# A change to a kernel

A Trainium2 kernel in raw Bass. Each change is traced through the code before it is run; then its result is given, and at the end why.

## The inputs

From the reference program:

~~~python
D_MODEL = 2048
BATCH = 1
SEQ = 256
DEPTH = 1
D_MIX = D_MODEL
D_RWKV = D_MIX // 2
RWKV_HEAD = 64
RWKV_HEADS = D_RWKV // RWKV_HEAD
D_POOL = D_MIX - D_RWKV
POOL_WINDOWS = (2, 4, 8, 16)
N_POOL_GROUPS = len(POOL_WINDOWS)
POOL_GROUP = D_POOL // N_POOL_GROUPS
DECAY_LORA = max(32, int(round(1.8 * D_RWKV ** 0.5 / 32)) * 32)
AAA_LORA = max(32, int(round(1.8 * D_RWKV ** 0.5 / 32)) * 32)
GATE_LORA = max(32, int(round(0.6 * D_RWKV ** 0.8 / 32)) * 32)
RWKV_SPLITS = (D_RWKV, 2 * D_RWKV, 3 * D_RWKV, 3 * D_RWKV + DECAY_LORA, 3 * D_RWKV + DECAY_LORA + AAA_LORA)
N_RWKV_COLS = 3 * D_RWKV + DECAY_LORA + AAA_LORA + GATE_LORA
D_IN = N_RWKV_COLS + D_POOL
D_FF = ((8 * D_MODEL // 3 + 255) // 256) * 256
CONV_WIDTH = 3
N_MOD = 6
RMS_EPS = 1e-6
GN_EPS = 64e-5
L2_EPS = 1e-12
ROPE_THETA = 500000.0
NORM_EPS = 1e-6
BLOCK = 128
MAX_POS_OFFSET = 1024
MLA_HEADS = D_MODEL // 128
MLA_NOPE = 128
MLA_ROPE = 64
MLA_V = 128
MLA_QK = MLA_NOPE + MLA_ROPE
def setup_inputs(seed=0):
    out = dict(first_inputs(seed))
    for name, value in second_inputs(seed + 1).items():
        if name != "x":
            out[name + "_2"] = value
    return out
def setup_inputs(seed=0):
    import zlib
    import numpy as np
    out = dict(_drawn_inputs(seed))
    spreads = {}
    factors = {'b_ada': 3.097,
     'w2': 2.704,
     'a0': 4.572,
     'ln_x_w': 4.393,
     'ln_x_b': 8.0,
     'pool_b': 8.0,
     'conv_b': 8.0,
     'g_pre_2': 4.044,
     'g_post_2': 5.399,
     'g_kv_2': 8.0}
    for name, (base, spread) in spreads.items():
        noise = np.random.default_rng([zlib.crc32(name.encode()), seed]).standard_normal(out[name].shape)
        drawn = base * np.exp(spread * noise) if base else spread * noise
        out[name] = jnp.asarray(drawn.astype(out[name].dtype))
    for name, factor in factors.items():
        out[name] = (out[name] * factor).astype(out[name].dtype)
    return out
~~~

## The kernel

This version passes the check below. Parts that the changes do not touch are left out, as marked.

~~~python
from contextlib import ExitStack
import concourse.bass as bass
from concourse import mybir
F32 = mybir.dt.float32
F32R = mybir.dt.float32r
I32 = mybir.dt.int32
ACT = mybir.ActivationFunctionType
ALU = mybir.AluOpType
AX = mybir.AxisListType
P = 128
T = 256
D = 2048
DT = D // P
RT = 8
CH = 64
DECAY = 0.6065306597126334
KB = 1024
BASE = 16512
C_ONES, C_ID, C_BLK, C_MU, C_LOW, C_LOWT, C_INVC = 0, 128, 256, 384, 640, 1408, 2176
C_WKV = 2240
# ... lines 21 to 33 left out
    def up(self, name, k=1):
        self.n[name] = self.n.get(name, 0) + k
        return self.n[name]
    def at(self, name):
        return self.n.get(name, 0)
# ... lines 39 to 42 left out
    first = len(keys)
    keys += [("w_out", k) for k in range(16)]
    for i in range(12):
        up = [("up", i, k) for k in range(8)] if i < 11 else []
# ... lines 47 to 89 left out
def program(nc, xT_in, consts, att_consts, params, pos, w_ada, w_in, w2, a2, g2, pool_w, w_out, w_up, w_down,
            w_ada2, w_in2, w_kvb, w_mla, w_dil, w_o, out):
    ctx = ExitStack()
    with ctx:
        ctx.enter_context(nc.sbuf_tensor("arena", [P, (229344 - 16512) // 4 - 8], F32))
        def at(name, kb, shape, dt=F32):
            return nc.alloc_sbuf_tensor_at(name, shape, dt, offset=BASE + int(kb * KB))
        def sem(name):
            return ctx.enter_context(nc.semaphore(name))
        def sems(name, n):
            return [sem(f"{name}{k}") for k in range(n)]
        W0 = 96
# ... lines 102 to 108 left out
        con = at("con", 80, [P, C_WKV])
        par = at("par", 89, [P, N_PAR])
        mod = at("mod", 92.5, [P, 9 * DT])
        cact = at("cact", 93.25, [P, 32])
        small = at("small", 93.5, [P, 64])
        eps = at("eps", 93.75, [P, 4])
        pc = at("pc", 94, [P, RT, 4])
        gs = at("gs", 94.25, [P, DT])
        post = at("post", 94.75, [P, T], I32)
        ACTS = at("acts", W0, [P, DT, 2, T], F32R)
        AH, AL = ACTS[:, :, 0, :], ACTS[:, :, 1, :]
        rkv = at("rkv", W0 + 32, [P, 24, T])
# ... lines 121 to 127 stand in the diff
        g2b = at("g2b", W0 + 104, [P, 1024])
        pwt = at("pwt", W0 + 96, [P, 4, 2, T])
# ... lines 130 to 134 left out
        dsh = at("dsh", W0 + 110.25, [P, T])
        pa = [at(f"pa{b}", W0 + 104 + 1.125 * b, [P, 272]) for b in range(2)]
# ... lines 137 to 148 stand in the diff
        X = at("X", 64, [P, 2, RT, CH])
# ... lines 150 to 159 stand in the diff
        rstd = at("rstd", W0 + 88, [P, T])
# ... lines 161 to 170 left out
        HH = [at(f"hid_high{b}", W0 + place, [P, 4, T], F32R) for b, place in enumerate((32, 88))]
        HL = [at(f"hid_low{b}", W0 + place, [P, 4, T], F32R) for b, place in enumerate((36, 92))]
# ... lines 173 to 179 left out
        prod_e = at("prod_e", W0 + 86, [P, 512])
# ... lines 181 to 188 stand in the diff
        BL = at("mix_low", W0 + 40, [P, 8, T], F32R)
# ... lines 190 to 223 left out
        bank = [ctx.enter_context(nc.psum_tensor(f"bank{b}", [P, 512], F32)) for b in range(8)]
        def cc(start, n=P):
            return con[:, start:start + n]
        def flat(t):
            return t[:, :, :].rearrange("p a b -> p (a b)")
        def pr(name, k=0, n=1):
            return par[:, PAR[name][0] + k:PAR[name][0] + k + n]
        inputs_landed = sem("inputs_landed")
        extra_landed = sem("extra_landed")
# ... lines 233 to 241 left out
        x_full = sem("x_full")
        x_free = {b: sem(f"x_free{b}") for b in (4, 5, 7)}
# ... lines 244 to 249 left out
        ada_full = sem("ada_full")
        ada_free = sem("ada_free")
# ... lines 252 to 256 left out
        act_to_dve = sem("act_to_dve")
        dve_to_act = sem("dve_to_act")
        act_to_pe = sem("act_to_pe")
        gate_pool = sem("gate_pool")
        dve_to_pe = sem("dve_to_pe")
        k_full = sem("k_full")
        k_free = sems("k_free", 7)
        gate_pe = sem("gate_pe")
        gate_sp = sem("gate_sp")
        out_landed = sem("out_landed")
        h_ready = sem("h_ready")
        sq_done = sem("sq_done")
        sums_ready = sem("sums_ready")
        out_ready = sem("out_ready")
# ... lines 271 to 276 stand in the diff
        FIRST_TURNS = ((1, 7), (0, 16 + 3))
# ... lines 278 to 282 left out
        K_BANK, NK = (0, 1, 2, 3, 4, 5, 7), 7
        uses, use_of = [], {}
# ... lines 285 to 295 stand in the diff
            for k in range(2):
# ... lines 297 to 304 left out
            for n in LEVELS[1:]:
                for hb in range(2):
                    use(tt, "T1", n, hb)
                for hb in range(2):
# ... lines 309 to 314 stand in the diff
                for hb in range(2):
                    use(tt, "Z", c, hb)
# ... lines 317 to 489 left out
        def _(pool):
# ... lines 491 to 493 left out
            def after(ins):
                ins.then_inc(pool_seq, 1)
                pool.wait_ge(pool_seq, B.up("pool_seq"))
            def quarters(k, acc, prod, first):
                for q in range(4):
                    pool.wait_ge(f_landed[k % 2], 16 * (k // 2 + 1))
                    w = (AE if k < 4 * N_FIRST else AF)[k % 2][:, :].rearrange("p (j n) -> p j n", j=4)
                    for j in range(4):
                        col = cact[:, first + 4 * q + j:first + 4 * q + j + 1]
                        if q == j == 0:
                            ins = pool.tensor_scalar(acc[:, :], w[:, j, :], col, None, ALU.mult)
                        else:
                            after(pool.tensor_scalar(prod[:, :], w[:, j, :], col, None, ALU.mult))
                            ins = pool.tensor_tensor(acc[:, :], prod[:, :], acc[:, :], ALU.add)
# ... lines 508 to 510 left out
                    ins.then_inc(f_free, 1)
                    pool.wait_ge(f_free, k)
                pool.memset(small[:, 56:57], 0.0).then_inc(ada_sums, 1)
            def summed(o, src, n, first=0):
                for j in range(n):
# ... lines 516 to 518 left out
                    elif j:
                        after(pool.tensor_tensor(o[:, :], o[:, :], src[:, first + j, :], ALU.add))
# ... lines 521 to 526 stand in the diff
            for turn in range(11):
                if turn >= 2:
                    pool.wait_ge(ada_full, N_EARLY + 1 + turn - 1)
# ... lines 530 to 560 left out
        def _(pe):
            B = Book()
            def x_bank(b):
                pe.wait_ge(x_free[b], B.up(f"x_free{b}"))
                return bank[b]
            def x_done(mm):
                mm.then_inc(x_full, 1)
                B.up("x_full")
# ... lines 569 to 576 left out
            def mod_piece():
                t, q = divmod(B.up("piece") - 1, 5)
                if q == 4:
                    pe.wait_ge(row_done, t + 1)
                    for m in range(4):
                        mm = pe.matmul(bank[6][:, m:m + 1], ROW[home(t)][:, m * P:m * P + P], small[:, 39:40],
                                       start=True, stop=True)
                    mm.then_inc(ada_full, 1)
                    return
                if q == 0:
                    pe.wait_ge(ada_free, B.up("ada_free"))
                pe.wait_ge(a_landed[q], 16 * (t + 1))
                for j in range(4):
                    mm = pe.matmul(bank[6][32 * j:32 * j + 32, :], CB[home(t)][:, 4 * q + j, :],
                                   AD[q][:, 512 * j:512 * j + 512], start=q == 0, stop=q == 3, skip_group_check=True)
                mm.then_inc(a_free, 1)
# ... lines 593 to 694 left out
            for j in range(RT):
                o = x_bank(XB[n % 3])
                js = slice(j * P, j * P + P)
# ... lines 698 to 700 left out
            for j in range(0, RT, 2):
                o = x_bank(XB[n % 3])
                for m in range(2):
                    js = slice((j + m) * P, (j + m) * P + P)
                    pe.matmul(o[:, m * T:m * T + T], g2a[:, js], tg[:, :], start=True, stop=False)
                    mm = pe.matmul(o[:, m * T:m * T + T], g2b[0:32, js], tg2[0:32, :], start=False, stop=True)
                x_done(mm)
# ... lines 708 to 726 stand in the diff
                pe.wait_ge(x_free[b], B.at(f"x_free{b}") + 1)
            def k_bank(*key):
                n = use_of[key]
                if n >= NK:
                    pe.wait_ge(k_free[n % NK], n // NK)
                return bank[K_BANK[n % NK]]
            def k_done(mm):
                mm.then_inc(k_full, 1)
            def in_sbuf(*key):
                n = use_of[key]
                pe.wait_ge(k_free[n % NK], n // NK + 1)
# ... lines 738 to 777 stand in the diff
                cts = [slice(tt * P + CH * c, tt * P + CH * c + CH) for c in range(2)]
                o = [k_bank(tt, "M1", hb) for hb in range(2)]
# ... lines 780 to 786 left out
                def products(name, lhs):
                    for k in range(2):
                        o = [k_bank(tt, name, hb, k) for hb in range(2)]
                        for q in range(4):
                            j = 4 * k + q
                            for n, (hb, c) in enumerate(((0, 0), (1, 1), (0, 1), (1, 0))):
                                oq = o[hb][half[c], P * q:P * q + P].rearrange("p (m n) -> p m n", m=2)
                                mm = pe.matmul(oq, lhs[half[hb], j, cts[c]], AR[half[hb], j, tt, :, half[c]],
# ... lines 795 to 802 stand in the diff
                        for q in range(4):
# ... lines 804 to 814 left out
                for lv, n in enumerate(LEVELS[1:]):
# ... lines 816 to 825 left out
                    for hb in range(2):
# ... lines 827 to 829 left out
                                   lambda j, c: T1[half[c], hb, j, :])
# ... lines 831 to 836 stand in the diff
                    for k in range(2):
# ... lines 838 to 845 left out
                for c in range(2):
                    n = 2 * tt + c
                    rows, old = half[c], S[n % 2]
# ... lines 849 to 857 left out
                    for j in range(RT):
                        for hb in range(2):
                            mm = pe.matmul(o[hb][rows, CH * j:CH * j + CH], AR[half[hb], j, tt, 0, rows],
                                           old[half[hb], j, :], start=True, stop=True)
                            if j == RT - 1:
# ... lines 863 to 868 stand in the diff
                    pairs(oy, lambda j, hb: TOK["V"][rows, j, half[hb]], lambda j, hb: M35[rows, hb, j, 1, :],
# ... lines 870 to 881 left out
                    k_done(pairs(os, lambda j, hb: TOK["B"][rows, j, half[hb]], lambda j, hb: U[rows, hb, j, :],
# ... lines 883 to 901 stand in the diff
                paired(("w_out", k), k % 4)
            def tile_sums(o, total, squares, n, first, start=True):
                pe.matmul(o, cc(C_ONES), total[:, :], start=start, stop=False, skip_group_check=True)
                for j in range(n):
                    if first is not None:
                        pe.wait_ge(sq_done, first + j + 1)
# ... lines 908 to 928 left out
                    tiled([("up", 0, k) for k in range(3)], 0)
# ... lines 930 to 1081 left out
        def _(act):
# ... lines 1083 to 1095 left out
            def xw():
                act.wait_ge(x_full, B.up("x_full"))
            def from_dve():
                act.wait_ge(dve_to_act, B.up("dve_to_act"))
            def mod_piece(k=1):
                for _ in range(k):
                    t, q = divmod(B.up("piece") - 1, 5)
                    if q == 3:
                        act.wait_ge(a_free, 4 * (t + 1))
                        act.activation(ROW[home(t)][:, :], bank[6][:, :], ACT.Copy).then_inc(row_done, 1)
                    elif q == 4:
                        act.wait_ge(ada_full, t + 1 + (t >= 8))
                        col = mod_col(t)
                        act.activation(mod[:, col:col + 4], bank[6][:, 0:4], ACT.Copy).then_inc(ada_free, 1)
# ... lines 1110 to 1126 left out
            def sqrt_table():
                act.activation(small[:, 50:51], eps[:, 0:1], ACT.Sqrt)
# ... lines 1129 to 1153 left out
            for j in range(RT):
# ... lines 1155 to 1157 left out
                act.activation(aa[:, j, :], bank[b][:, T:2 * T], ACT.Sigmoid, bias=pr("a0", j)).then_inc(x_free[b], 1)
                n += 1
            for j in range(0, RT, 2):
                xw()
                b = XB[n % 3]
                act.activation(gg[:, j:j + 2, :], bank[b][:, :], ACT.Copy).then_inc(x_free[b], 1)
                n += 1
# ... lines 1165 to 1192 stand in the diff
                    for k in range(2):
                        o, f = k_get(tt, "tr", w, k)
                        act.activation(TOK[w][:, 4 * k:4 * k + 4, :], o[:, :], ACT.Copy).then_inc(f, 1)
                mod_piece(2)
                for n in LEVELS[1:]:
                    for hb in range(2):
# ... lines 1199 to 1204 stand in the diff
                mod_piece()
# ... lines 1206 to 1228 stand in the diff
                act.wait_ge(bank_free[k % 4], freed[UNIT["w_out", k]])
                act.activation(sq[:, k, :], xT[:, k, :], ACT.Square).then_inc(sq_done, 1)
# ... lines 1231 to 1235 left out
            def finish():
                from_dve()
                act.activation(sil[:, :], sil[:, :], ACT.Silu).then_inc(act_to_dve, 1)
# ... lines 1239 to 1419 left out
        def _(v):
            B = Book()
            f32 = lambda t: t.bitcast(F32)
            def seq(ins):
                ins.then_inc(dve_seq, 1)
                v.wait_ge(dve_seq, B.up("dve_seq"))
# ... lines 1426 to 1437 left out
            def xw():
                v.wait_ge(x_full, B.up("x_full"))
# ... lines 1440 to 1442 left out
            def from_act():
                v.wait_ge(act_to_dve, B.up("act_to_dve"))
# ... lines 1445 to 1453 left out
                seq(v.tensor_tensor(mod[:, col:col + n], mod[:, col:col + n], pr("b_ada", col, n), ALU.add))
            def ada_take(col, n=4):
                v.wait_ge(ada_full, N_EARLY + 1 + B.up("ada_full"))
                v.tensor_tensor(mod[:, bass.ds(col, n)], bank[6][:, 0:n], par[:, bass.ds(col + PAR["b_ada"][0], n)],
                                ALU.add).then_inc(ada_free, 1)
            def wide(name, n, k=0):
                return pr(name, k, n).unsqueeze(2).broadcast_to([P, n, T])
# ... lines 1461 to 1528 left out
            for k in range(8):
                ahead("pool", k)
                added(raw[k % 2][:, 16:272], k % 4)
                src = raw[k % 2]
# ... lines 1533 to 1540 left out
                seq(v.tensor_tensor(dsh[:, 0:16], cur[:, 16:32], cc(C_INVC + 16 * (k // 2), 16), ALU.mult))
# ... lines 1542 to 1547 stand in the diff
                cur, prev = raw[k % 2][:, 16:272], raw[k % 2][:, 15:271]
                seq(v.tensor_tensor(dsh[:, :], prev, cur, ALU.subtract))
# ... lines 1550 to 1571 stand in the diff
                v.wait_ge(k_full, n + 1)
                return bank[K_BANK[n % NK]], k_free[n % NK]
            def act_moved(*key):
# ... lines 1575 to 1631 stand in the diff
                        seq(v.tensor_copy(t[:, hb, :, :], cmask[:, IDENT, :].unsqueeze(1).broadcast_to([P, RT, CH])))
# ... lines 1633 to 1635 left out
                for k in range(2):
                    for hb in range(2):
# ... lines 1638 to 1640 left out
                        v.copy_predicated(XT[:, hb, 4 * k:4 * k + 4, :], mask(LOWT, 4),
                                          heads(o[:, :], 4)[:, :, 0:CH]).then_inc(f, 1)
# ... lines 1643 to 1647 left out
                for lv, n in enumerate(LEVELS[1:]):
                    for hb in range(2):
                        if n != LEVELS[-1]:
                            o, f = k_get(tt, "DX", n, hb)
# ... lines 1652 to 1657 stand in the diff
                    rows = slice(CH * c, CH * c + CH)
                    n = 2 * tt + c
                    for hb in range(2):
                        o, f = k_get(tt, "Z", c, hb)
                        v.tensor_tensor(Z[rows, hb, :, :], heads(o[rows, :]), Z[rows, hb, :, :], ALU.add).then_inc(f, 1)
                    o, f = k_get(tt, "S", c)
                    v.tensor_tensor(stmp[:, :, :], heads(o[:, :]), S[n % 2][:, :, :], ALU.add).then_inc(f, 1)
# ... lines 1665 to 1671 stand in the diff
                    v.tensor_tensor(y, heads(o[:, :]), y, ALU.add).then_inc(f, 1)
            for k in range(4):
                o, f = k_get("mean", k)
                v.scalar_tensor_tensor(kkn[:, 2 * k:2 * k + 2, :], o[:, :].rearrange("p (a b) -> p a b", a=2),
                                       -1.0 / 64, vT[:, 2 * k:2 * k + 2, :], ALU.mult, ALU.add).then_inc(f, 1)
# ... lines 1677 to 1679 left out
            v.reciprocal(hn[:, :, :], hn[:, :, :]).then_inc(norms_ready, 1)
# ... lines 1681 to 1684 left out
            for k in range(4):
                act_moved("varb", k)
# ... lines 1687 to 1700 stand in the diff
                seq(v.memset(rawu[b][:, 0:2], 0.0))
# ... lines 1702 to 1735 left out
            h_tiles(3 * DT, hf2, ("up", 0, 2))
# ... lines 1737 to 2045 left out
    con = np.zeros((P, C_WKV), np.float32)
# ... lines 2047 to 2061 left out
        before = near & ((col >= row) if m == 1 else True)
# ... lines 2063 to 2072 left out
    for first, sign in ((0, -1), (16, 1)):
# ... lines 2074 to 2080 left out
    con, att, freq = constants()
# ... lines 2082 to 2089 left out
        b_ada=np.concatenate([columns(inputs["b_ada"]), columns(inputs["b_ada_2"])], 1),
        norm1_g=columns(inputs["norm1_g"]), mu=columns(mu), w0=columns(inputs["w0"]), a0=columns(inputs["a0"]),
        k_k=columns(inputs["k_k"]), k_a=columns(inputs["k_a"]), r_k=columns(inputs["r_k"]),
        ln_w=columns(inputs["ln_x_w"]), ln_b=columns(inputs["ln_x_b"]), pool_b=columns(inputs["pool_b"]),
        pool_s=columns(inputs["pool_scale"]), norm2_g=columns(inputs["norm2_g"]), conv=cw,
# ... lines 2095 to 2112 left out
~~~

## The check

Each version is built for the chip and then run in the instruction-level simulator with its race detector on. The run must end, and the outputs must be finite and agree with the reference within bounds. A version can fail by a data race, a semaphore race, a deadlock, NaN or inf, wrong values, a read of memory that it has not written, or a refusal by the build. The simulator fills memory that was never written with NaN and refuses most reads of bytes that still belong to an earlier tile.

## Change 1, to the kernel above

~~~diff
--- before.py
+++ after.py
@@ -121,7 +121,7 @@
         aa = at("aa", W0 + 56, [P, RT, T])
         gg = at("gg", W0 + 64, [P, RT, T])
         sg = at("sg", W0 + 72, [P, RT, T])
-        yp = at("yp", W0 + 80, [P, RT, T])
+        yp = at("yp", W0 + 88, [P, RT, T])
         zp = at("zp", W0 + 88, [P, RT, T])
         w2a2 = at("w2a2", W0 + 96, [P, 1024])
         g2a = at("g2a", W0 + 100, [P, 1024])
@@ -137,12 +137,16 @@
         AR = at("AR", W0, [P, RT, 2, 2, P])
         Bt = at("Bt", W0 + 16, [P, RT, T])
         Kt = at("Kt", W0 + 24, [P, RT, T])
+        kk = at("kk", W0 + 96, [P, RT, T])
+        kksq = at("kksq", W0 + 80, [P, RT, T])
+        ktmp = at("ktmp", W0 + 104, [P, T])
+        begins = at("begins", W0 + 105, [P, T])
+        exn = at("exn", 48, [P, RT, T])
+        exq = at("exq", 56, [P, RT, T])
+        rk = [at(f"rk{b}", W0 + place, [P, 4, T]) for b, place in enumerate((84, 96))]
         kkn = at("kkn", 48, [P, RT, T])
         tmp1 = at("tmp1", 56, [P, RT, T])
-        csum = at("csum", 64, [P, RT, T])
-        ex = at("ex", 72, [P, RT, T])
-        tmp2 = at("tmp2", W0 + 88, [P, RT, T])
-        scanm = at("scanm", W0 + 96, [P, RT, T])
+        yo = at("yo", W0 + 96, [P, RT, T])
         bon = at("bon", W0 + 32, [P, RT, T])
         M24 = at("M24", 48, [P, 2, RT, 2, CH])
         M35 = at("M35", 56, [P, 2, RT, 2, CH])
@@ -150,10 +154,10 @@
         XT = at("XT", 68, [P, 2, RT, CH])
         T1 = at("T1", 72, [P, 2, RT, CH])
         U = at("U", 76, [P, 2, RT, CH])
-        TOK = {w: at(f"{w}tok", W0 + 88 + 4 * k, [P, RT, P]) for k, w in enumerate("BKV")}
+        TOK = {w: at(f"{w}tok", W0 + 72 + 4 * k, [P, RT, P]) for k, w in enumerate("BKV")}
         Z = at("Z", W0 + 100, [P, 2, RT, CH])
         stmp = at("stmp", W0 + 60, [P, RT, CH])
-        cmask = at("cmask", W0 + 108, [P, 15, CH])
+        cmask = at("cmask", W0 + 104, [P, 15, CH])
         S = [at(f"S{g}", W0 + 56 + 2 * g, [P, RT, CH]) for g in range(2)]
         sq = at("sq", W0 + 72, [P, DT, T])
         hn = at("hn", 94.5, [P, 2, DT])
@@ -181,8 +185,8 @@
         AG = [at(f"adg{k}", W0 + 100 + 2 * k, [P, 512]) for k in range(2)]
         prod_g = at("prod_g", W0 + 104, [P, 512])
         acc_g = [at("acc_g0", W0 + 106, [P, 2, T])[:, :, :], at("acc_g1", W0 + 99, [P, 10, T])[:, 0:10:9, :]]
-        CB = [at(f"c_wide{k}", W0 + place, [P, DT, 32]) for k, place in enumerate((104, 107))]
-        ROW = [at(f"mod_row{k}", W0 + place, [P, 512]) for k, place in enumerate((106, 109))]
+        CB = [at(f"c_wide{k}", W0 + place, [P, DT, 32]) for k, place in enumerate((107.75, 107))]
+        ROW = [at(f"mod_row{k}", W0 + place, [P, 512]) for k, place in enumerate((109.75, 109))]
         acc2 = [at(f"acc2{b}", W0 + 106 + 2 * b, [P, 512]) for b in range(2)]
         prod2 = at("prod2", W0 + 70, [P, 512])
         BH = at("mix_high", W0 + 32, [P, 8, T], F32R)
@@ -271,6 +275,9 @@
         oo_scaled = sem("oo_scaled")
         half_taken = sem("half_taken")
         norms_ready = sem("norms_ready")
+        keys_ready = sem("keys_ready")
+        bonus_go = sem("bonus_go")
+        bonus_ready = sem("bonus_ready")
         block = ctx.enter_context(nc.Block())
         XB = (4, 5, 7)
         N_EARLY, N_FIRST, N_FFN, N_LATE = 8 + 11, 2, 11, 4
@@ -285,11 +292,6 @@
         def use(*key):
             use_of[key] = len(uses)
             uses.append(key)
-        use("kk")
-        for k in range(4):
-            use("kkb", k)
-        for k in range(4):
-            use("bonus", k)
         for tt in range(2):
             for hb in range(2):
                 use(tt, "M1", hb)
@@ -309,6 +311,9 @@
                     if n != LEVELS[-1]:
                         use(tt, "DX", n, hb)
                     use(tt, "DXT", n, hb)
+            if tt == 0:
+                for k in range(4):
+                    use("bonus", k)
             for hb in range(2):
                 use(tt, "ZV", hb)
             for c in range(2):
@@ -521,6 +526,12 @@
             pool.wait_ge(act_to_dve, 1)
             for t, (block, _) in enumerate(FIRST_TURNS):
                 quarters(4 * t, acc_e[t], prod_e, DT * block)
+            pool.wait_ge(bonus_go, 1)
+            for h in range(2):
+                js = slice(4 * h, 4 * h + 4)
+                after(pool.tensor_tensor(rk[h][:, :, :], rkv[:, js, :], rkv[:, 8 + 4 * h:12 + 4 * h, :], ALU.mult))
+                pool.tensor_tensor(rk[h][:, :, :], rk[h][:, :, :], pr("r_k", 4 * h, 4).unsqueeze(2).broadcast_to([P, 4, T]),
+                                   ALU.mult).then_inc(bonus_ready, 1)
             summed(ssum, sq, 14)
             pool.memset(small[:, 57:58], 0.0).then_inc(sums_ready, 1)
             B.up("sq_done", 2)
@@ -708,19 +719,49 @@
                 n += 1
             for k in range(8):
                 paired(("pool", k), k % 4)
+            def pooled(groups):
+                for g in groups:
+                    o = x_bank(XB[g % 3])
+                    for m in range(2):
+                        for k in range(2):
+                            mm = pe.matmul(o[:, m * T:m * T + T], pwt[:, g, k, m * P:m * P + P], zp[:, 2 * g + k, :],
+                                           start=(k == 0), stop=(k == 1))
+                    x_done(mm)
+            def token_sums(o, src):
+                ends = cc(C_BLK).rearrange("p (a n) -> p a n", a=2)[:, :, 0]
+                for tt in range(2):
+                    for j in range(RT):
+                        mm = pe.matmul(o[:, DT * tt + 2 * j:DT * tt + 2 * j + 2], src[:, j, tt * P:tt * P + P], ends,
+                                       start=True, stop=True)
+                return mm
+            def spread(o, k):
+                for m in range(2):
+                    for tt in range(2):
+                        for hb in range(2):
+                            h = 2 * (2 * k + m) + hb
+                            mm = pe.matmul(o[CH * hb:CH * hb + CH, m * T + tt * P:m * T + tt * P + P],
+                                           hn[:, tt, h:h + 1].broadcast_to([P, CH]), cc(C_ID), start=True, stop=True)
+                return mm
             for k in range(24):
+                if k == 4:
+                    pe.wait_ge(extra_landed, 80)
+                    pe.wait_ge(dve_to_pe, B.up("dve_to_pe"))
+                    pooled((0, 1, 2))
+                elif k == 6:
+                    pooled((3,))
+                elif k == 18:
+                    o = x_bank(5)
+                    pe.wait_ge(act_to_pe, B.up("act_to_pe"))
+                    x_done(token_sums(o, kksq))
+                elif k == 20:
+                    pe.wait_ge(norms_ready, B.up("norms_ready"))
+                    for g in range(3):
+                        x_done(spread(x_bank(XB[g]), g))
+                elif k == 22:
+                    x_done(spread(x_bank(4), 3))
                 paired(("rkv", k), k % 4)
                 if k == 12:
                     ada(*acc_e)
-            pe.wait_ge(extra_landed, 80)
-            pe.wait_ge(dve_to_pe, B.up("dve_to_pe"))
-            for g in range(4):
-                o = x_bank(XB[g % 3])
-                for m in range(2):
-                    for k in range(2):
-                        mm = pe.matmul(o[:, m * T:m * T + T], pwt[:, g, k, m * P:m * P + P], zp[:, 2 * g + k, :],
-                                       start=(k == 0), stop=(k == 1))
-                x_done(mm)
             for b in range(4):
                 pe.wait_ge(bank_free[b], B.at(f"bank_free{b}") + 1)
             for b in XB:
@@ -738,40 +779,10 @@
             def block_sums(name, src):
                 for k in range(4):
                     o = k_bank(name, k)
-                    k_done(pe.matmul(o[:, :], cc(C_BLK), src[:, 2 * k:2 * k + 2, :], start=True, stop=True))
-            def token_sums(name, src):
-                o = k_bank(name)
-                ends = cc(C_BLK).rearrange("p (a n) -> p a n", a=2)[:, :, 0]
-                for tt in range(2):
-                    for j in range(RT):
-                        mm = pe.matmul(o[:, DT * tt + 2 * j:DT * tt + 2 * j + 2], src[:, j, tt * P:tt * P + P], ends,
-                                       start=True, stop=True)
-                k_done(mm)
-            def spread(name):
-                pe.wait_ge(norms_ready, B.up("norms_ready"))
-                for k in range(4):
-                    o = k_bank(name, k)
-                    for m in range(2):
-                        for tt in range(2):
-                            for hb in range(2):
-                                h = 2 * (2 * k + m) + hb
-                                mm = pe.matmul(o[CH * hb:CH * hb + CH, m * T + tt * P:m * T + tt * P + P],
-                                               hn[:, tt, h:h + 1].broadcast_to([P, CH]), cc(C_ID), start=True, stop=True)
-                    k_done(mm)
-            pe.wait_ge(act_to_pe, B.up("act_to_pe"))
-            token_sums("kk", tmp1)
+                    k_done(pe.matmul(o[:, :], cc(C_BLK), src(k), start=True, stop=True))
+            pe.wait_ge(dve_to_pe, B.up("dve_to_pe"))
             pe.wait_ge(c_ready, 2)
-            for p in range(2):
-                mod_piece()
-            spread("kkb")
-            for p in range(3):
-                mod_piece()
-            pe.wait_ge(dve_to_pe, B.up("dve_to_pe"))
-            block_sums("bonus", tmp2)
-            for p in range(5):
-                mod_piece()
-            pe.wait_ge(dve_to_pe, B.up("dve_to_pe"))
-            state = B.at("dve_to_pe")
+            state = B.at("dve_to_pe") + 2
             half = [slice(0, CH), slice(CH, P)]
             for tt in range(2):
                 ts = slice(tt * P, tt * P + P)
@@ -795,8 +806,12 @@
                                                start=True, stop=True)
                                 if q == 3 and n > 1:
                                     k_done(mm)
+                if tt == 0:
+                    pe.wait_ge(dve_to_pe, B.up("dve_to_pe"))
                 products("M24", Bt)
                 mod_piece()
+                if tt == 0:
+                    pe.wait_ge(dve_to_pe, B.up("dve_to_pe"))
                 for w, src in (("B", Bt), ("K", Kt), ("V", rkv[:, 16:24, :])):
                     for k in range(2):
                         o = k_bank(tt, "tr", w, k)
@@ -831,6 +846,10 @@
                         blocks((tt, "DXT", n, hb), lambda j, c: T1[half[c], hb, j, :],
                                lambda j, c: XT[half[c], hb, j, :])
                     mod_piece()
+                if tt == 0:
+                    pe.wait_ge(bonus_ready, 2)
+                    block_sums("bonus", lambda k: rk[k // 2][:, k % 2 * 2:k % 2 * 2 + 2, :])
+                    mod_piece()
                 for k in range(2):
                     in_sbuf(tt, "tr", "V", k)
                 for hb in range(2):
@@ -863,6 +882,7 @@
                                 k_done(mm)
                     k_done(pairs(k_bank(tt, "YS", c), lambda j, hb: old[half[hb], j, :],
                                  lambda j, hb: AR[half[hb], j, tt, 1, rows], True, True))
+                    mod_piece()
                     os, oy = k_bank(tt, "S", c), k_bank(tt, "Y", c)
                     pairs(os, lambda j, hb: TOK["K"][rows, j, half[hb]], lambda j, hb: TOK["V"][rows, j, half[hb]],
                           True, False)
@@ -883,19 +903,21 @@
                                  False, True))
                     k_done(pairs(oy, lambda j, hb: U[rows, hb, j, :], lambda j, hb: M24[rows, hb, j, 1, :],
                                  False, True))
-                    if c == 0:
-                        mod_piece()
+                    mod_piece()
             for k in ("S", "Y"):
                 in_sbuf(1, k, 1)
             pe.wait_ge(dve_to_pe, B.up("dve_to_pe", 4))
-            block_sums("mean", rkv[:, 16:24, :])
+            block_sums("mean", lambda k: rkv[:, 16 + 2 * k:18 + 2 * k, :])
+            for p in range(3):
+                mod_piece()
+            pe.wait_ge(act_to_pe, B.up("act_to_pe"))
+            k_done(token_sums(k_bank("var"), tmp1))
             for p in range(2):
                 mod_piece()
-            pe.wait_ge(act_to_pe, B.up("act_to_pe"))
-            token_sums("var", tmp1)
-            mod_piece()
-            spread("varb")
-            for p in range(2):
+            pe.wait_ge(norms_ready, B.up("norms_ready"))
+            for k in range(4):
+                k_done(spread(k_bank("varb", k), k))
+            for p in range(3):
                 mod_piece()
             pe.wait_ge(dve_to_pe, B.up("dve_to_pe"))
             for k in range(16):
@@ -1165,28 +1187,26 @@
             for k in range(8):
                 unit("pool", k)
                 copy_raw(k % 4, k % 2)
+            B.up("x_full", 4)
             for k in range(24):
                 unit("rkv", k)
                 copy_raw(k % 4, k % 2)
+                if k == 17:
+                    act.wait_ge(keys_ready, 1)
+                    act.activation(kksq[:, :, :], kk[:, :, :], ACT.Square).then_inc(act_to_pe, 1)
+                    sqrt_table()
+                elif k == 18:
+                    xw()
+                    act.activation(hn[:, :, :], bank[5][:, 0:2 * DT], ACT.Sqrt).then_inc(x_free[5], 1)
+                elif k == 21:
+                    act.activation(exn[:, :, :], sg[:, :, :], ACT.Exp, scale=-DECAY).then_inc(act_to_dve, 1)
+                elif k == 22:
+                    act.activation(exq[:, :, :], sg[:, :, :], ACT.Exp, scale=DECAY).then_inc(act_to_dve, 1)
             B.up("x_full", 4)
             def k_get(*key):
                 n = use_of[key]
                 act.wait_ge(k_full, n + 1)
                 return bank[K_BANK[n % NK]], k_free[n % NK]
-            from_dve()
-            act.activation(tmp1[:, :, :], kkn[:, :, :], ACT.Square).then_inc(act_to_pe, 1)
-            sqrt_table()
-            o, f = k_get("kk")
-            act.activation(hn[:, :, :], o[:, 0:2 * DT], ACT.Sqrt).then_inc(f, 1)
-            mod_piece(5)
-            from_dve()
-            act.activation(ex[:, :, :], csum[:, :, :], ACT.Exp, scale=-DECAY).then_inc(act_to_dve, 1)
-            from_dve()
-            act.activation(ex[:, :, :], csum[:, :, :], ACT.Exp, scale=DECAY).then_inc(act_to_dve, 1)
-            mod_piece(5)
-            from_dve()
-            act.activation(ex[:, :, :], csum[:, :, :], ACT.Exp, scale=-DECAY).then_inc(act_to_dve, 1)
-            from_dve()
             for tt in range(2):
                 mod_piece(2)
                 for w in "BKV":
@@ -1199,6 +1219,8 @@
                         o, f = k_get(tt, "T1", n, hb)
                         act.activation(T1[:, hb, :, :], o[:, :], ACT.Copy).then_inc(f, 1)
                     mod_piece(2)
+                if tt == 0:
+                    mod_piece()
                 for hb in range(2):
                     o, f = k_get(tt, "ZV", hb)
                     act.activation(Z[:, hb, :, :], o[:, :], ACT.Copy).then_inc(f, 1)
@@ -1206,23 +1228,27 @@
                 for c in range(2):
                     n = 2 * tt + c
                     rows = slice(CH * c, CH * c + CH)
+                    if n == 0:
+                        for k in range(4):
+                            u = use_of["bonus", k]
+                            act.wait_ge(k_free[u % NK], u // NK + 1)
                     o, f = k_get(tt, "YS", c)
                     act.activation(rkv[:, 16:24, CH * n:CH * n + CH], o[:, :].rearrange("p (a b) -> p a b", a=RT),
                                    ACT.Copy).then_inc(f, 1)
-                    mod_piece()
+                    mod_piece(2)
                     for hb in range(2):
                         o, f = k_get(tt, "U", c, hb)
                         act.activation(U[rows, hb, :, :], o[rows, :], ACT.Copy).then_inc(f, 1)
-                    mod_piece(2 if c == 0 else 1)
+                    mod_piece(2)
             act.wait_ge(k_free[use_of[("mean", 3)] % NK], use_of[("mean", 3)] // NK + 1)
             act.activation(tmp1[:, :, :], kkn[:, :, :], ACT.Square).then_inc(act_to_pe, 1)
             sqrt_table()
-            mod_piece(2)
+            mod_piece(3)
             o, f = k_get("var")
             act.activation(hn[:, :, :], o[:, 0:2 * DT], ACT.Sqrt, bias=eps[:, 1:2], scale=1.0 / 64).then_inc(f, 1)
-            mod_piece(3)
+            mod_piece(5)
             from_dve()
-            act.activation(AH[:, 0:8, :], tmp2[:, :, :], ACT.Copy)
+            act.activation(AH[:, 0:8, :], yo[:, :, :], ACT.Copy)
             act.activation(AH[:, 8:16, :], yp[:, :, :], ACT.Copy).then_inc(act_to_dve, 1)
             ahead(UNIT["w_out", 2])
             for k in range(16):
@@ -1542,6 +1568,31 @@
                 v.tensor_tensor(zp[:, k, 0:16], dsh[:, 0:16], src[:, 16:32], ALU.subtract).then_inc(raw_free, 1)
                 v.wait_ge(raw_free, 6 + k)
             B.n["raw_free"] = 13
+            v.memset(small[:, 61:62], 0.0).then_inc(dve_to_pe, 1)
+            seq(v.memset(begins[:, :], 1.0))
+            seq(v.memset(begins[:, :].rearrange("p (n c) -> p n c", c=CH)[:, :, 0:1], 0.0))
+            def chunk_sums(first, n):
+                for j in range(first, first + n):
+                    seq(v.tensor_tensor_scan(sg[:, j, :], begins[:, :], sg[:, j, :], 0.0, ALU.mult, ALU.add))
+            def pooled(groups):
+                for g in groups:
+                    xw()
+                    b = XB[g % 3]
+                    for m in range(2):
+                        k = 2 * g + m
+                        ins = v.tensor_scalar(yp[:, k, :], bank[b][:, m * T:m * T + T], pr("pool_b", k), pr("pool_s", k),
+                                              ALU.add, ALU.mult)
+                    ins.then_inc(x_free[b], 1)
+                    B.up(f"x_free{b}")
+            def scaled(k, b):
+                xw()
+                v.tensor_tensor(kk[:, 2 * k:2 * k + 2, :], kk[:, 2 * k:2 * k + 2, :],
+                                bank[b][:, :].rearrange("p (a b) -> p a b", a=2), ALU.mult).then_inc(x_free[b], 1)
+                B.up(f"x_free{b}")
+                v.wait_ge(x_free[b], B.at(f"x_free{b}") + 1)
+            def gained(first, n):
+                js = slice(first, first + n)
+                seq(v.tensor_tensor(aa[:, js, :], kk[:, js, :], aa[:, js, :], ALU.mult))
             for k in range(24):
                 ahead("rkv", k)
                 added(raw[k % 2][:, 16:272], k % 4)
@@ -1550,22 +1601,45 @@
                 v.scalar_tensor_tensor(rkv[:, k, :], dsh[:, :], pr("mu", k), cur, ALU.mult, ALU.add)\
                     .then_inc(raw_free, 1)
                 v.wait_ge(raw_free, B.up("raw_free"))
-                if k == 7:
+                if k == 4:
+                    pooled((0, 1, 2))
+                elif k == 5:
+                    chunk_sums(0, 4)
+                elif k == 6:
+                    pooled((3,))
+                elif k == 7:
+                    chunk_sums(4, 4)
                     v.wait_ge(f_free, 4 * N_FIRST)
-                if k == 13:
-                    v.wait_ge(ada_full, 9)
-                    v.tensor_copy(mod[:, 76:80], bank[6][:, 4:8])
-                    v.tensor_tensor(mod[:, 124:128], bank[6][:, 0:4], pr("b_ada", 124, 4), ALU.add).then_inc(ada_free, 1)
-            v.memset(small[:, 61:62], 0.0).then_inc(dve_to_pe, 1)
-            for g in range(4):
-                xw()
-                b = XB[g % 3]
-                for m in range(2):
-                    k = 2 * g + m
-                    ins = v.tensor_scalar(yp[:, k, :], bank[b][:, m * T:m * T + T], pr("pool_b", k), pr("pool_s", k),
-                                          ALU.add, ALU.mult)
-                ins.then_inc(x_free[b], 1)
-                B.up(f"x_free{b}")
+                elif 8 <= k < 16:
+                    j = k - 8
+                    seq(v.tensor_scalar(kk[:, j, :], rkv[:, k, :], pr("k_k", j), None, ALU.mult))
+                    seq(v.scalar_tensor_tensor(ktmp[:, :], aa[:, j, :], -1.0, rkv[:, k, :], ALU.add, ALU.mult))
+                    seq(v.scalar_tensor_tensor(rkv[:, k, :], ktmp[:, :], pr("k_a", j), rkv[:, k, :], ALU.mult, ALU.add))
+                    if j == 5:
+                        v.wait_ge(ada_full, 9)
+                        v.tensor_copy(mod[:, 76:80], bank[6][:, 4:8])
+                        v.tensor_tensor(mod[:, 124:128], bank[6][:, 0:4], pr("b_ada", 124, 4), ALU.add).then_inc(ada_free, 1)
+                    elif j == 7:
+                        v.memset(small[:, 61:62], 0.0).then_inc(keys_ready, 1)
+                elif k == 16:
+                    for rows, first in ((slice(0, CH), 0), (slice(CH, P), CH)):
+                        seq(v.tensor_copy(cmask[rows, 0:14, :], con[rows, C_MU:C_MU + 14 * P].rearrange(
+                            "p (m n) -> p m n", m=14)[:, :, first:first + CH]))
+                        seq(v.tensor_copy(cmask[rows, 14, :], con[rows, C_ID + first:C_ID + first + CH]))
+                elif k == 18:
+                    B.up("x_full")
+                    B.up("x_free5")
+                    v.wait_ge(x_free[5], B.at("x_free5") + 1)
+                    seq(v.tensor_scalar(hn[:, :, :], hn[:, :, :], 1e-12, None, ALU.max))
+                    v.reciprocal(hn[:, :, :], hn[:, :, :]).then_inc(norms_ready, 1)
+                elif k == 20:
+                    for g in range(3):
+                        scaled(g, XB[g])
+                elif k == 21:
+                    gained(0, 6)
+                elif k == 22:
+                    scaled(3, 4)
+                    gained(6, 2)
             r, k_, vT = rkv[:, 0:8, :], rkv[:, 8:16, :], rkv[:, 16:24, :]
             def k_get(*key):
                 n = use_of[key]
@@ -1575,57 +1649,28 @@
                 n = use_of[key]
                 v.wait_ge(k_free[n % NK], n // NK + 1)
             v.wait_ge(unit_done, FIRST_PART)
+            v.wait_ge(act_to_dve, B.up("act_to_dve", 2))
+            ahead_of = lambda t: flat(t).rearrange("p (q c m) -> p q c m", c=2, m=CH)
+            arow = AR[:, :, :, :, :].rearrange("p j a s n -> p (j a) s n")[:, :, 0, :].rearrange("p q (c m) -> p q c m", c=2)
+            for c in range(2):
+                seq(v.scalar_tensor_tensor(arow[:, :, c, 1:CH], ahead_of(kk)[:, :, c, 1:CH], -1.0,
+                                           ahead_of(exn)[:, :, c, 0:CH - 1], ALU.mult, ALU.mult))
+                seq(v.tensor_scalar(arow[:, :, c, 0:1], ahead_of(kk)[:, :, c, 0:1], -1.0, None, ALU.mult))
+            v.tensor_tensor(Bt[:, :, :], aa[:, :, :], exq[:, :, :], ALU.mult).then_inc(dve_to_pe, 1)
             widen_c(0, 0)
-            v.tensor_tensor(kkn[:, :, :], k_, wide("k_k", 8), ALU.mult).then_inc(dve_to_act, 1)
-            seq(v.memset(scanm[:, :, :], 1.0))
-            sm = flat(scanm).rearrange("p (n c) -> p n c", c=CH)
-            seq(v.memset(sm[:, :, 0:1], 0.0))
-            seq(v.scalar_tensor_tensor(csum[:, :, :], aa[:, :, :], -1.0, wide("k_a", 8), ALU.add, ALU.mult))
-            seq(v.scalar_tensor_tensor(k_, csum[:, :, :], 1.0, k_, ALU.add, ALU.mult))
-            act_moved("kk")
-            seq(v.tensor_scalar(hn[:, :, :], hn[:, :, :], 1e-12, None, ALU.max))
-            v.reciprocal(hn[:, :, :], hn[:, :, :]).then_inc(norms_ready, 1)
-            seq(v.tensor_tensor(tmp2[:, :, :], r, k_, ALU.mult))
-            v.tensor_tensor(tmp2[:, :, :], tmp2[:, :, :], wide("r_k", 8), ALU.mult).then_inc(dve_to_pe, 1)
-            seq(v.tensor_tensor_scan(flat(csum), flat(scanm), flat(sg), 0.0, ALU.mult, ALU.add))
-            for k in range(4):
-                o, f = k_get("kkb", k)
-                v.tensor_tensor(kkn[:, 2 * k:2 * k + 2, :], kkn[:, 2 * k:2 * k + 2, :],
-                                o[:, :].rearrange("p (a b) -> p a b", a=2), ALU.mult).then_inc(f, 1)
-            v.memset(small[:, 61:62], 0.0).then_inc(dve_to_act, 1)
-            for k in range(4):
-                act_moved("kkb", k)
-            def tiles(t):
-                return t.rearrange("p j (a n) -> p j a n", a=2)
-            from_act()
-            ends = flat(ex).rearrange("p (j n c) -> p j n c", j=8, c=CH)
-            seq(v.tensor_copy(pc[:, :, :], ends[:, :, :, CH - 1]))
-            v.tensor_tensor(AR[:, :, :, 1, :], tiles(r), tiles(ex[:, :, :]), ALU.mult).then_inc(dve_to_act, 1)
-            seq(v.tensor_tensor(Bt[:, :, :], kkn[:, :, :], aa[:, :, :], ALU.mult))
-            v.wait_ge(dve_to_act, 6)
-            for k in range(4):
-                o, f = k_get("bonus", k)
-                v.tensor_tensor(bon[:, 2 * k:2 * k + 2, :], o[:, :].rearrange("p (a b) -> p a b", a=2),
-                                vT[:, 2 * k:2 * k + 2, :], ALU.mult).then_inc(f, 1)
-            from_act()
-            seq(v.tensor_tensor(Kt[:, :, :], k_, ex[:, :, :], ALU.mult))
-            seq(v.tensor_tensor(Bt[:, :, :], Bt[:, :, :], ex[:, :, :], ALU.mult))
-            v.tensor_tensor(csum[:, :, :], csum[:, :, :], sg[:, :, :], ALU.subtract).then_inc(dve_to_act, 1)
-            for rows, first in ((slice(0, CH), 0), (slice(CH, P), CH)):
-                seq(v.tensor_copy(cmask[rows, 0:14, :], con[rows, C_MU:C_MU + 14 * P].rearrange(
-                    "p (m n) -> p m n", m=14)[:, :, first:first + CH]))
-                seq(v.tensor_copy(cmask[rows, 14, :], con[rows, C_ID + first:C_ID + first + CH]))
-            v.memset(S[0][:, :, :], 0.0).then_inc(dve_to_act, 1)
-            from_act()
-            v.scalar_tensor_tensor(AR[:, :, :, 0, :], tiles(kkn[:, :, :]), -1.0, tiles(ex[:, :, :]), ALU.mult,
-                                   ALU.mult).then_inc(dve_to_pe, 1)
+            v.tensor_tensor(AR[:, :, :, 1, :], r.rearrange("p j (a n) -> p j a n", a=2),
+                            exn[:, :, :].rearrange("p j (a n) -> p j a n", a=2), ALU.mult).then_inc(dve_to_pe, 1)
+            v.tensor_tensor(Kt[:, :, :], k_, exq[:, :, :], ALU.mult).then_inc(dve_to_pe, 1)
+            seq(v.tensor_copy(pc[:, :, :], flat(exn).rearrange("p (j n c) -> p j n c", j=8, c=CH)[:, :, :, CH - 1]))
+            seq(v.memset(S[0][:, :, :], 0.0))
+            v.memset(small[:, 61:62], 0.0).then_inc(bonus_go, 1)
             def mask(k, n):
                 return cmask[:, k, :].bitcast(I32).unsqueeze(1).broadcast_to([P, n, CH])
             def heads(t, n=RT):
                 return t.rearrange("p (a b) -> p a b", a=n)
             LOW, LOWT, IDENT = 2, 8, 14
             both = cmask[:, 0:2, :].rearrange("p a b -> p (a b)").unsqueeze(1).broadcast_to([P, 4, P])
-            v.wait_ge(dve_to_pe, 4)
+            v.wait_ge(dve_to_pe, 5)
             for tt in range(2):
                 for hb in range(2):
                     for t in (X, XT):
@@ -1652,6 +1697,11 @@
                             v.copy_predicated(X[:, hb, :, :], mask(LOW + lv + 1, RT), heads(o[:, :])).then_inc(f, 1)
                         o, f = k_get(tt, "DXT", n, hb)
                         v.copy_predicated(XT[:, hb, :, :], mask(LOWT + lv + 1, RT), heads(o[:, :])).then_inc(f, 1)
+                if tt == 0:
+                    for k in range(4):
+                        o, f = k_get("bonus", k)
+                        v.tensor_tensor(bon[:, 2 * k:2 * k + 2, :], o[:, :].rearrange("p (a b) -> p a b", a=2),
+                                        vT[:, 2 * k:2 * k + 2, :], ALU.mult).then_inc(f, 1)
                 for hb in range(2):
                     act_moved(tt, "ZV", hb)
                 for c in range(2):
@@ -1665,7 +1715,7 @@
                     act_moved(tt, "S", c)
                     v.tensor_tensor(S[(n + 1) % 2][:, :, :], stmp[:, :, :],
                                     pc[:, :, n].unsqueeze(2).broadcast_to([P, RT, CH]), ALU.mult).then_inc(dve_to_pe, 1)
-                    v.wait_ge(dve_to_pe, 4 + n + 1)
+                    v.wait_ge(dve_to_pe, 5 + n + 1)
                     act_moved(tt, "YS", c)
                     o, f = k_get(tt, "Y", c)
                     y = rkv[:, 16:24, CH * n:CH * n + CH]
@@ -1687,14 +1737,14 @@
             seq(v.tensor_tensor(kkn[:, :, :], kkn[:, :, :], wide("ln_w", 8), ALU.mult))
             seq(v.tensor_tensor(kkn[:, :, :], kkn[:, :, :], wide("ln_b", 8), ALU.add))
             seq(v.tensor_tensor(kkn[:, :, :], kkn[:, :, :], bon[:, :, :], ALU.add))
-            seq(v.tensor_tensor(tmp2[:, :, :], kkn[:, :, :], gg[:, :, :], ALU.mult))
+            seq(v.tensor_tensor(yo[:, :, :], kkn[:, :, :], gg[:, :, :], ALU.mult))
             v.memset(small[:, 61:62], 0.0).then_inc(dve_to_act, 1)
             from_act()
-            seq(v.tensor_tensor(AL[:, 0:8, :], tmp2[:, :, :], f32(AH[:, 0:8, :]), ALU.subtract))
+            seq(v.tensor_tensor(AL[:, 0:8, :], yo[:, :, :], f32(AH[:, 0:8, :]), ALU.subtract))
             v.tensor_tensor(AL[:, 8:16, :], yp[:, :, :], f32(AH[:, 8:16, :]), ALU.subtract).then_inc(dve_to_pe, 1)
             v.memset(small[:, 61:62], 0.0).then_inc(gate_pe, 1)
             v.memset(small[:, 62:63], 0.0).then_inc(gate_sp, 1)
-            B.n["dve_to_pe"] = 9
+            B.n["dve_to_pe"] = 10
             with_bias(N_EARLY + 1, 2 * DT, 3 * DT)
             seq(v.scalar_tensor_tensor(gs[:, :], mod[:, 4 * DT:5 * DT], 1.0, pr("norm2_g", 0, DT), ALU.add, ALU.mult))
             for b in range(2):
~~~

### Trace

1. Hunks in order.
 - Map: yp to W0+88 (zp's bytes); new kk (+96), kksq (+80), ktmp (+104), begins (+105), exn (48), exq (56), rk (+84, +96), yo (+96). TOK to +72, cmask to +104, CB[0] to +107.75, ROW[0] to +109.75. csum, ex, tmp2, scanm removed.
 - Semaphores: keys_ready, bonus_go, bonus_ready.
 - Bank-ring uses: "kk" and "kkb" dropped; "bonus" moved into tt 0, after "DXT".
 - Pool builds rk.
 - PE: pooled, token_sums and spread move into the rkv loop on banks 4, 5, 7; dve_to_pe waits and mod_piece calls re-spread.
 - ACT: Square, Sqrt and two Exps move into the rkv loop.
 - DVE: scans, keys, masks and gains move into the loop; AR, Bt, Kt are rebuilt.

2. Does yp on top of zp destroy zp early? Group g reads `zp[:, 2 * g + k, :]`; DVE writes yp rows 2g and 2g+1, the same two rows, only after `xw()`. `x_done(mm)` is on the group's last matmul, and TensorE matmuls complete in program order. Groups 0 to 2 touch rows 0..5, group 3 rows 6..7. Closed.

3. kk at +96..104 covers pwt ([P,4,2,256] fp32, 8 KiB). Its first write is at k=8; DVE's `pooled((3,))` at k=6 has waited for the last reader. extra_landed is still waited at 80, now before rkv unit 4. Where those DMAs are issued is left out.

4. begins (+105..106) and ktmp (+104..105) lie over pa (+104..106.25) and g2b. begins is written after the pool loop, whose last trip ends in `v.wait_ge(raw_free, 6 + k)`. g2b was consumed by PE before the pool units. cmask (15*256 B, +104..107.75) covers both; it is written at k=16, after their last DVE uses, each under `seq`. The raw buffers' address is left out.

5. kksq at +80..88 holds prod_e (+86..88). DVE waits `f_free` 8 at k=7, and keys_ready follows at k=15, so Pool is done before ACT's Square. acc_e is read by `ada(*acc_e)` at k=12; ACT reaches Square after unit 17. Closed for any acc_e address.

6. Bank protocol. After the gg loop at x_full = N: pooled N+1..N+4, squares N+5, spreads N+6..N+9. ACT's `B.up("x_full", 4)` and then `xw()` gives N+5; its later up of 4 gives N+9. DVE counts four, skips one at k=18, then takes four. All agree. x_free: DVE records ACT's release with `B.up("x_free5")` and waits at+1, the form PE uses for released banks.

7. Can the loop lock? PE before unit 18 waits for Square. That needs unit 17 (already issued) and keys_ready, from DVE trip 15. PE before unit 20 waits norms_ready from DVE trip 18; that needs unit 18 and ACT's Sqrt after copy 18. PE before unit 22 needs bank 4, freed by `scaled(0, 4)` in trip 20. Every dependency points to an earlier unit, so none closes a cycle.

8. exn and exq are written by ACT at k=21 and k=22, before DVE's `v.wait_ge(unit_done, FIRST_PART)` that used to precede writes at 48 and 56. Are these weight slots of rkv units 22 and 23? The ring's addresses are left out. The printed lines show only that ACT has passed `unit("rkv", 21)` and `unit("rkv", 22)`. This stays open. sg itself is ready: the scans end at trip 7, and keys_ready orders ACT after them.

9. Arithmetic. The scan multiplies the state by begins (0 at each chunk start), so in-place sg becomes the inclusive sum, row by row. The old exclusive exponent equals the inclusive one a step earlier: `arow[:, :, c, 1:CH]` uses `exn ... 0:CH - 1`, and column 0 gets factor 1. `k + ktmp*k_a` equals the old product. `gained(0, 6)` follows scaled 0..2, rows 0..5; `gained(6, 2)` follows scaled 3. Bt = kk·a·exq. Values match.

10. dve_to_pe. The old `v.wait_ge(dve_to_pe, 4)` followed three local increments, so one came earlier. Now: memset 2, Bt 3, AR 4, Kt 5. PE waits 2 at k=4, 3 before M1, 4 before M24, 5 before the transposes; state is 3+2 = 5. Chunks raise it to 9, matching `B.up("dve_to_pe", 4)`, and AL makes 10, the new `B.n`. dve_to_act loses five increments and five ACT waits; act_to_dve loses one increment net, and the count that DVE waits for falls by one too.

11. `S[0]` is zeroed after the increment to 5, so may PE read it early? `seq(v.memset(S[0]...))` precedes bonus_go; Pool waits for that, and PE waits `bonus_ready` 2 before ZV and the chunk loop. Closed by this path, not by dve_to_pe.

12. Bonus. Pool reads r and the modified k after bonus_go. rk[0] (+84..88) replaces kksq, already consumed; rk[1] (+96..100) replaces kk rows 0..3, whose DVE reads ended under seq or before it. bon overwrites r only after PE consumed rk. ACT's YS overwrite of V waits for all four bonus k_free values. Use order DXT, bonus, ZV matches PE. Pool touches only SBUF.

13. TOK (+72..84) covers sg and kksq rows 0..3. ACT writes it only after a transpose reaches PSUM, which follows dve_to_pe 5 and hence both Exps. Z (+100) follows kk's last read; yo (+96..104) follows rk[1] and Z, after the mean and variance. exn and exq are replaced by M24 and M35 after `v.wait_ge(dve_to_pe, 5)`.

14. CB[0] 107.75..109.75 and ROW[0] 109.75..111.75 clear cmask exactly at 107.75. ROW[0] covers dsh (110.25); ACT writes it after PE pieces that follow `c_ready` 2, set after the loop. CB[1] at 107..109 overlaps CB[0], but the old cmask at 108..111.75 already overlapped CB[1], so home 1 was not in use there; `home` itself is left out.

15. Mod pieces. ACT before: 10 + 2·20 + 5 = 55. After: 2·23 + 1 + 8 = 55, with five later levels. PE: minus 10, plus 1 for bonus, plus 3 per tt (6), plus 3 in the tail: unchanged. The ten removed are two whole turns, so phase is kept until bonus, where both sides add one. In the tail PE's third piece (q=4) needs row_done, which ACT gives after Square, whose mean inputs PE already issued. Some PE pieces inside tt are left out, so the interleaving after the phase shift is not fully checked.

16. No printed line shows a failure. The riskiest new access is exn at 48, with unseen slots; next is the shifted mod_piece interleaving. The riskiest access that does close is S[0], ordered by `pe.wait_ge(bonus_ready, 2)`. The forecast is a pass, with a race at 48..64 or a deadlock as the residual chance.

Verdict before the run: it passes the check (chance of passing: 70 in 100).

### Result

The version passed the check. It also gave the right result on a Trainium2 chip.

## Why change 1 passed

A near version failed with a data race:

~~~text
RaceCondition: Single-core race (core 0)
WRITE(rkv_78) without proper synchronization with prior op READ(rkv_78) which is DVE instruction #301, but this WRITE is only synchronized with DVE instructions through #300.
Prior Instruction I-26077 : DVE TensorTensor wait:S[k_full]>=47 out=[dt.float32@bon_111_set+1024:[[2048, 128], [1, 512]]] in=[dt.float32@bank4_set:[[512, 128], [1, 512]], dt.float32@rkv_78_set+5120:[[6144, 128], [1, 512]]] op=AluOpType.mult  update:S[k_free4]++1
[cut]
~~~

From that version to this one:

~~~diff
--- before.py
+++ after.py
@@ -1229,4 +1229,8 @@
                     n = 2 * tt + c
                     rows = slice(CH * c, CH * c + CH)
+                    if n == 0:
+                        for k in range(4):
+                            u = use_of["bonus", k]
+                            act.wait_ge(k_free[u % NK], u // NK + 1)
                     o, f = k_get(tt, "YS", c)
                     act.activation(rkv[:, 16:24, CH * n:CH * n + CH], o[:, :].rearrange("p (a b) -> p a b", a=RT),
~~~

The easiest place to break is V, `rkv[:, 16:24, ...]`. This change moves the bonus multiply, which reads `vT`, into tile 0 on DVE. ACT's first "YS" copy then overwrites columns of the same V rows.

ACT's wait for "YS" on `k_full` covers PE's product, not every DVE read. The added loop closes this: before the n == 0 copy ACT runs `act.wait_ge(k_free[u % NK], u // NK + 1)` for all four bonus uses, and each multiply increments its `k_free` on completion.

Without those lines the near version raced. Its message shows a DVE multiply reading `rkv_78_set+5120`, which is row 20, and writing `bon_111_set+1024`, so this is bonus k = 2. `k_full>=47` means use 46: 46 % 7 = 4 gives `k_free4` and bank4, and the new wait there is for 7. The unnamed write is likely the "YS" copy. It was ordered only through #300, likely bonus 1, by PE's reuse of a freed bank.

In the kernel before the change, DVE did the bonus multiplies before the `S[0]` memset that incremented `dve_to_act`, and the last `from_dve()` that ACT ran before the tile loop held that whole loop behind it.

The deciding rule comes from the code and the message, and the Trainium skill's architecture page agrees: engines synchronize only through semaphores.

The trace in hindsight. Step 12 decided it: "ACT's YS overwrite of V waits for all four bonus k_free values" is the wait that the near version lacked.

One figure is false. Step 4 gives "pa (+104..106.25)"; two buffers of 272 × 4 = 1088 bytes, the second at 105.125, end at 106.1875, still inside cmask's range, so nothing changes. The `mod_piece` totals in step 15 (55 on ACT, ten removed and ten added on PE) and the `dve_to_pe` values in step 10 recount correctly.

Step 8 (exn and exq at 48 to 64) and part of steps 3, 4, 14 and 15 rested on left-out lines. The pass settles those points for the simulator, and the chip run gave the right result.

To carry over. When a read is moved later into a loop where another engine overwrites the same buffer, find the semaphore by which the writer waits for every one of those reads. A wait for the writer's own input bank covers only those reads that the bank's producer had waited for.
